# A change to a kernel

A Trainium2 kernel in raw Bass. Each change is traced through the code before it is run; then its result is given, and at the end why.

## The inputs

From the reference program:

~~~python
D_MODEL = 1024
BATCH = 1
SEQ = 1024
DEPTH = 1
MIX_WIDTH = D_MODEL
RWKV_WIDTH = MIX_WIDTH // 2
RWKV_HEAD_DIM = 64
RWKV_HEADS = RWKV_WIDTH // RWKV_HEAD_DIM
RWKV_DECAY_LORA = 64
RWKV_AAA_LORA = 64
RWKV_GATE_LORA = 128
RWKV_GN_EPS = 64e-5
GLA_WIDTH = MIX_WIDTH - RWKV_WIDTH
GLA_HEADS = 4
GLA_DV = GLA_WIDTH // GLA_HEADS
GLA_DK = GLA_DV // 2
GLA_KEY_WIDTH = GLA_HEADS * GLA_DK
GLA_GATE_LORA = 16
GLA_GATE_TEMP = 16.0
GLA_CHUNK = 64
CONV_WIDTH = 3
PLE_DIM = 256
D_FF = -(-8 * D_MODEL // (3 * 256)) * 256
NORM_EPS = 1e-6
RWKV_SPLITS = (RWKV_WIDTH, 2 * RWKV_WIDTH, 3 * RWKV_WIDTH,
               3 * RWKV_WIDTH + 2 * RWKV_DECAY_LORA,
               3 * RWKV_WIDTH + 2 * RWKV_DECAY_LORA + RWKV_AAA_LORA)
RWKV_IN_WIDTH = RWKV_SPLITS[-1] + RWKV_GATE_LORA
GLA_SPLITS = (2 * GLA_KEY_WIDTH + GLA_WIDTH, 2 * GLA_KEY_WIDTH + 2 * GLA_WIDTH)
GLA_IN_WIDTH = GLA_SPLITS[-1] + 2 * GLA_GATE_LORA
IN_WIDTH = RWKV_IN_WIDTH + GLA_IN_WIDTH
GRID_W = 64
def setup_inputs(seed=0):
    out = dict(first_inputs(seed))
    for name, value in second_inputs(seed + 1).items():
        if name != "x":
            out[name + "_2"] = value
    return out
def setup_inputs(seed=0):
    import zlib
    import numpy as np
    out = dict(_drawn_inputs(seed))
    spreads = {}
    factors = {'rwkv_ln_b': 5.857,
     'gla_a_up': 3.0,
     'ple_gate_b': 8.0,
     'ctx_2': 6.264,
     'c_ctx_2': 3.003,
     'b_ada_2': 3.407,
     'norm1_g_2': 8.0,
     'norm2_g_2': 22.074,
     'dw_bias_2': 36.919,
     'conv_ln_g_2': 51.803,
     'conv_ln_b_2': 47.371,
     'rpb_2': 25.1,
     'final_g_2': 21.769}
    for name, (base, spread) in spreads.items():
        noise = np.random.default_rng([zlib.crc32(name.encode()), seed]).standard_normal(out[name].shape)
        drawn = base * np.exp(spread * noise) if base else spread * noise
        out[name] = __import__('jax').numpy.asarray(drawn.astype(out[name].dtype))
    for name, factor in factors.items():
        out[name] = (out[name] * factor).astype(out[name].dtype)
    return out
~~~

## The kernel

This version passes the check below. Parts that the changes do not touch are left out, as marked.

~~~python
import math
from contextlib import ExitStack
import numpy as np
import concourse.bass as bass
from concourse import mybir
F32 = mybir.dt.float32
F32R = mybir.dt.float32r
ALU = mybir.AluOpType
ACTF = mybir.ActivationFunctionType
AX = mybir.AxisListType
PART = 128
TOK = 1024
HALF = 512
D = 1024
DC = D // PART
CH = 64
NBLK = TOK // PART
# ... lines 18 to 27 left out
CTX = 256
HEADS = 8
GRID = 64
# ... lines 31 to 52 left out
        ps, pq = pos[:, None], pos[None, :]
# ... lines 54 to 101 left out
class Count:
    real = False
    def __init__(self, nc, name, step):
        self.sem, self.step, self.n, self.at = nc.alloc_semaphore(name), step, 0, {}
    def one(self, *name):
        self.n += 1
        if name:
            self.at[name] = self.n
        return self.sem, self.step
# ... lines 111 to 123 left out
    def wait_ge(self, *marks):
        for counter, n in marks:
            if counter.real and n > self.seen.get(counter, 0):
                self.seen[counter] = n
                self.e.wait_ge(counter.sem, n * counter.step)
# ... lines 129 to 132 left out
def two(x):
    return x.rearrange("p (h t) -> p h t", h=2)
def half(h):
    return slice(h * HALF, (h + 1) * HALF)
def blk(n):
    return slice(n * PART, (n + 1) * PART)
# ... lines 139 to 147 left out
        self.rows, self.at, self.n = [], {}, 0
    def add(self, name, ap2d):
        self.at[name] = self.n
# ... lines 151 to 156 left out
class Kernel:
    def __init__(self, nc, ins, out):
# ... lines 159 to 162 left out
        self.dve = self.engine("dve", nc.vector)
        self.pool = self.engine("pool", nc.gpsimd)
# ... lines 165 to 171 stand in the diff
        self.ps = nc.alloc_psum_tensor("ps", [PART, 8, HALF], F32)
        self.room, self.made, self.also = 0, 0, {}
        self.dram = {}
        for n, shape in (("h", (PART, DC, TOK)), ("la", (NBLK, PART, 512)), ("sg", (2, NBLK + 1, PART, RW)), ("lo", (3, PART, TOK)),
                         ("nd", (2, LANES, PART, CH)), ("zd", (2, 8, 4, 2, 2, 16, 16)), ("v", (PART, 4, TOK)), ("y_gla", (PART, 4, TOK)),
                         ("rpb", (HEADS, RPB_R, GRID, PART))):
            self.dram[n] = nc.dram_tensor(f"{n}_dram", shape, F32, kind="Internal").ap()
# ... lines 179 to 182 left out
    def transfer(self, name):
        t = Count(self.nc, name, 16)
        self.counters.append(t)
        return t
    def sb(self, name, shape, dt=F32):
        n = 4
        for s in shape[1:]:
            n *= s
        self.made += 1
        t = self.nc.alloc_sbuf_tensor_at(f"{name}_{self.made}", shape, dt, offset=self.base + self.room)
        self.room += -(-n // 32) * 32
        assert self.base + self.room <= self.nc.sbuf_usable_end, (name, self.room)
        return t
    def meet(self, me, name, *more):
        me.at["end", name] = me.n
        if more:
            self.also[name] = more
        me.wait_ge(*(other["end", name] for other in self.engines), *self.also.get(name, ()))
    def col(self, name, k=0, rows=PART):
        at = self.cols_at[name] + k
        return self.cols[0:rows, at:at + 1]
# ... lines 204 to 218 left out
        for program in (self.sp_program, self.pe_program, self.act_program, self.dve_program, self.pool_program):
            program()
    def plan(self):
        i, sb = self.i, self.sb
# ... lines 223 to 236 left out
        c.add("c_2", i["c_2"].rearrange("a (n p) -> (a n) p", p=PART))
        c.add("c_ctx", i["c_ctx_2"].rearrange("(n p) -> n p", p=PART))
        self.columns, self.cols_at, self.nt = c, c.at, -(-c.n // PART)
        self.base = -(-self.nc.sbuf_base // 32) * 32
# ... lines 241 to 246 stand in the diff
        self.plan_block1()
        self.room = r0
# ... lines 249 to 254 stand in the diff
        self.A = sb("A1", [PART, DC, TOK])
        r2 = self.room
        self.x_row = sb("x_row", [PART, D])
        self.x_inv, self.x_tmp = sb("x_inv", [PART, TOK]), sb("x_tmp", [PART, 2, TOK])
        self.room = r2
# ... lines 260 to 267 left out
        self.room = r3
# ... lines 269 to 275 left out
        self.room = r3
        self.g_tmp = sb("g_tmp", [PART, 2, TOK])
        self.room = r2
        self.rkv = sb("r_rkv", [PART, 12, TOK])
        r4 = self.room
        self.rw = [sb(f"rw{s}", [PART, 2048]) for s in range(2)]
# ... lines 282 to 284 left out
        self.room = r4
# ... lines 286 to 290 left out
        self.room = r4
# ... lines 292 to 301 left out
        self.room = r0 + 4 * TOK * 4
        self.NM, self.BK = [sb("s_NM", [PART, LANES, 2, CH]) for k in range(3)], sb("s_BK", [PART, LANES, 2, CH])
        self.room = r2 + 8 * TOK * 4
        self.VT = sb("s_VT", [PART, NSUB, 4, CH])
        self.room = r4
        self.r_hones, self.r_hsel2, self.r_gup = sb("r_hones", [PART, PART]), sb("r_hsel", [PART, 2]), sb("r_gup", [PART, RW])
        self.r_sglo2, self.r_u1, self.r_u2, self.r_u3 = (sb(n, [PART, TOK]) for n in ("r_sglo", "r_u1", "r_u2", "r_u3"))
        self.room = r2
        self.ow = [sb(f"ow{s}", [PART, 2048]) for s in range(2)]
        self.an1 = sb("an_inv", [PART, TOK]), sb("an_tmp", [PART, 2, TOK])
        self.room = r1
        self.hn = [sb(n, [PART, DC, TOK], F32R) for n in ("hn_h", "hn_l")]
        self.act_g, self.act_h = sb("act_g", [PART, TOK]), sb("act_h", [PART, TOK])
        self.f1 = self.mlp_tiles(2)
        self.f1n = sb("f_inv", [PART, TOK]), sb("f_tmp", [PART, 2, TOK])
        self.room = r1
        self.B2 = sb("B1_again", [PART, DC, TOK])
        self.pw = [sb(f"pw{s}", [PART, 2048]) for s in range(2)]
        self.an2 = sb("an_inv", [PART, TOK]), sb("an_tmp", [PART, 2, TOK])
        self.ple_e = sb("ple_e", [PART, DC, TOK])
        self.pT, self.p_row = sb("pT", [PART, 2, TOK]), sb("p_row", [PART, NBLK, 256])
        self.ple_t = [sb("ple_t", [PART, TOK]) for n in range(2)]
    def mlp_tiles(self, nb):
        t = {}
        for name, cols, dt in (("uw", nb * D, F32), ("uh", nb * D, F32R), ("ul", nb * D, F32R), ("dw", D, F32), ("dh", D, F32R),
                               ("dl", D, F32R), ("hh", TOK, F32R), ("hl", TOK, F32R)):
            t[name] = [self.sb(name, [PART, cols], dt) for k in range(2)]
# ... lines 329 to 339 stand in the diff
        r3 = self.room
        self.b2n = sb("b2_inv", [PART, TOK]), sb("b2_tmp", [PART, 2, TOK])
        self.room = r3
        self.q, self.qr, self.kr = (sb(n, [PART, 4, TOK]) for n in ("b_q", "b_qr", "b_kr"))
        self.VV, self.kc, self.vc = sb("b_VV", [PART, ROWS - 1, RW]), sb("b_kc", [PART, 4, CTX]), sb("b_vc", [PART, 2, RW])
        self.bias = sb("a_bias", [PART, 4, RPB_R, GRID])
        r4 = self.room
        self.cw = [sb(f"cw{s}", [PART, 2048]) for s in range(2)]
        r5 = self.room
        self.hc, self.crow = sb("b_hc", [PART, DC, CTX]), sb("b_crow", [PART, 2, D])
        self.cn = sb("b_cinv", [PART, CTX]), sb("b_ctmp", [PART, 2, CTX])
        self.rp = sb("b_rp", [HEADS * RPB_R, PART])
        self.room = r5
        self.swap, self.cp = sb("b_swap", [PART, PART]), sb("b_cp", [PART, 4, TOK + TAPS - 1])
        self.room = r4
# ... lines 355 to 358 left out
        self.room = r3
        self.mw = [sb(f"mw{s}", [PART, 2048]) for s in range(2)]
        self.room = r2
        self.hx = [sb(n, [PART, DC, TOK], F32R) for n in ("hx2_h", "hx2_l")]
# ... lines 363 to 365 left out
        self.room = r2
        self.ln = sb("l_inv", [PART, TOK]), sb("l_tmp", [PART, 2, TOK])
        self.o_row = [sb("o_row", [PART, D]) for n in range(2)]
    def sp_program(self):
# ... lines 370 to 376 left out
        self.rwkv_scan_sp()
        self.rwkv_out_sp()
# ... lines 379 to 387 stand in the diff
        self.mlp2_sp()
        self.last_sp()
    def pe_program(self):
# ... lines 391 to 397 left out
        self.rwkv_scan_pe()
        self.rwkv_out_pe()
# ... lines 400 to 408 stand in the diff
        self.mlp2_pe()
        self.last_pe()
    def act_program(self):
# ... lines 412 to 418 left out
        self.rwkv_scan_act()
        self.rwkv_out_act()
# ... lines 421 to 429 stand in the diff
        self.mlp2_act()
        self.last_act()
    def dve_program(self):
# ... lines 433 to 440 left out
        self.rwkv_out_dve()
# ... lines 442 to 465 stand in the diff
        for g, (mats, kc, m, nb) in enumerate(groups):
            if g >= 2:
                sp.wait_ge(self.pe[tag, last[g - 2]])
            slot = slots[g % 2][:, 0:kc * nb * m].rearrange("p (c n) -> p c n", c=kc)
            wide = nb * m // len(mats)
# ... lines 471 to 476 stand in the diff
        for mats, kc, m, nb in groups:
# ... lines 478 to 484 stand in the diff
            slot = slots[g % 2][:, 0:kc * nb * m].rearrange("p (c n) -> p c n", c=kc)
            pe.wait_ge(self.t_w[g % 2][tag, "w", g])
            for b in range(nb):
                if j >= 2:
                    pe.wait_ge(evac(j - 2))
                for h in range(nh):
# ... lines 491 to 496 stand in the diff
        v, y, t = (self.st[:, k, 0:n] for k in range(3))
        dve.wait_ge(*sums)
# ... lines 499 to 509 left out
    def over_dve(self, tag, cols, tmp):
        dve = self.dve
        nb, heads = cols.shape[1], cols.shape[2]
        wide = tmp[:, 0:nb * PART].rearrange("p (b h w) -> p b h w", b=nb, h=heads)
        dve.c.tensor_copy(wide, cols.unsqueeze(3).to_broadcast([PART, nb, heads, PART // heads])).then_inc(*dve.one(tag, "wide"))
    def over_pe(self, tag, nb, tmp):
        pe = self.pe
        pe.wait_ge(self.dve[tag, "wide"])
        for t in range(nb):
            tr = pe.e.transpose(self.ps[:, 6 + t // 4, (t % 4) * PART:(t % 4 + 1) * PART], tmp[:, blk(t)], self.ident[:])
        tr.then_inc(*pe.one(tag, "over"))
    def token_sums_pe(self, src, sel, col, nb, *name):
        pe = self.pe
        for t in range(nb):
            mm = pe.e.matmul(self.ps[:, 4, col + 2 * t:col + 2 * t + 2], src[:, blk(t)], sel, start=True, stop=True)
        mm.then_inc(*pe.one(*name))
    def rms_act(self, tag, x, inv, tmp, n=DC, nb=NBLK, ready=()):
        act = self.act
        act.wait_ge(*ready)
        for c in range(n):
            if c >= 3:
                act.wait_ge(self.dve[tag, "add", c - 2])
            act.e.activation(inv if c == 0 else tmp[:, c % 2, :], x(c), ACTF.Square).then_inc(*act.one(tag, "sq", c))
        self.rsqrt_act(tag, 2 * nb)
        act.wait_ge(self.pe[tag, "over"])
        nh = -(-nb * PART // HALF)
        act.c.activation(inv.rearrange("p (h t) -> p h t", h=nh), self.ps[:, 6:6 + nh, 0:nb * PART // nh], ACTF.Copy).then_inc(*act.one(tag, "inv"))
    def rms_dve(self, tag, width, inv, tmp, n=DC, nb=NBLK, ready=()):
        dve = self.dve
        dve.wait_ge(*ready)
        for c in range(1, n):
            dve.wait_ge(self.act[tag, "sq", c], self.act[tag, "sq", 0])
            dve.c.tensor_tensor(inv, inv, tmp[:, c % 2, :], ALU.add).then_inc(*dve.one(tag, "add", c))
        self.rsqrt_dve(tag, 2 * nb, [self.pe[tag, "sums"]], ALU.mult, 1.0 / width, ALU.add, 1e-6)
        self.over_dve(tag, self.st[:, 1, 0:2 * nb].rearrange("p (b two) -> p b two", two=2)[:, :, 0:1], tmp[:, 0, :])
        dve.wait_ge(self.act[tag, "inv"])
    def rms_pe(self, tag, inv, tmp, n=DC, nb=NBLK):
        self.pe.wait_ge(self.dve[tag, "add", n - 1])
        self.token_sums_pe(inv, self.ones[:, 0:2], 0, nb, tag, "sums")
        self.over_pe(tag, nb, tmp[:, 0, :])
# ... lines 550 to 562 left out
        sp = self.sp
        sp.e.dma_start(self.ident[:], self.i["k_ident"]).then_inc(*self.t_misc.one("ident"))
        sp.wait_ge(self.dve["zeroed"])
        for at, k, src in self.columns.rows:
# ... lines 567 to 583 left out
        sp, x = self.sp, self.i["x"].rearrange("b (n p) c -> n p (b c)", p=PART)
# ... lines 585 to 591 left out
    def load_x_pe(self):
        pe = self.pe
        for t in range(NBLK):
# ... lines 595 to 597 left out
            for c in range(DC):
                tr = pe.e.transpose(self.ps[:, c // 4, (c % 4) * PART:(c % 4 + 1) * PART], self.x_row[:, blk(c)], self.ident[:])
# ... lines 600 to 605 left out
    def load_x_dve(self):
# ... lines 607 to 612 left out
        dve.wait_ge(self.t_h["x_kept"])
        self.normed_dve(lambda c: self.A[:, c, :], lambda c: self.A[:, c, :], self.x_inv[:], "norm_mix_pre")
        self.meet(dve, "load_x")
    def gla_groups(self):
        w = self.i["w_in"].rearrange("a k n -> (a k) n")
        return [([w[:, 1856 + 256 * g:2112 + 256 * g]], DC, PART, 2) for g in range(6)] + [([w[:, 3392:3424]], DC, 32, 1)]
    def gla_in_sp(self):
        sp, i = self.sp, self.i
        sp.wait_ge(self.dve["aup0"])
        for d in range(2):
# ... lines 623 to 641 stand in the diff
                if j >= 2:
                    act.wait_ge(self.dve["g_cv", j - 2])
                act.e.activation(two(self.g_zp[j % 2][:, 1:TOK + 1]), self.bank2(j), ACTF.Copy).then_inc(*act.one("g_read", j))
            elif j < 12:
                act.e.activation(two(self.g_gate[:, j - 8, :]), self.bank2(j), ACTF.Silu).then_inc(*act.one("g_read", j))
            else:
                act.e.activation(two(self.g_alo[:]), self.bank2(j, 32), ACTF.Copy).then_inc(*act.one("g_read", j))
            if 1 <= j < 9:
                act.wait_ge(self.dve["g_cv", j - 1])
                act.e.activation(self.g_qkv[:, j - 1, :], self.g_cv[(j - 1) % 2][:], ACTF.Silu).then_inc(*act.one("g_qkv", j - 1))
# ... lines 652 to 659 left out
    def gla_in_dve(self):
# ... lines 661 to 665 left out
        for n in range(8):
            z, o = self.g_zp[n % 2], self.g_cv[n % 2]
            dve.wait_ge(self.act["g_read", n])
            if n >= 2:
                dve.wait_ge(self.act["g_qkv", n - 2])
            dve.c.tensor_scalar(o[:], z[:, 0:TOK], self.col("conv", n), None, ALU.mult).then_inc(*dve.one())
            dve.c.scalar_tensor_tensor(out=o[:], in0=z[:, 1:TOK + 1], scalar=self.col("conv", n + 8), in1=o[:], op0=ALU.mult, op1=ALU.add) \
# ... lines 673 to 678 stand in the diff
            dve.wait_ge(self.pe["g_la", 4 * n + 3])
# ... lines 680 to 687 left out
        sp, i = self.sp, self.i
# ... lines 689 to 699 left out
    def gla_scan_pe(self):
        pe, act, dve, pool, ps = self.pe, self.act, self.dve, self.pool, self.ps
        pe.wait_ge(self.t_misc["gmask"], dve["gla0"], pool["Kb0"])
        for t in range(NBLK):
# ... lines 704 to 706 left out
            for d in range(2):
                for pr in range(2):
                    for s in range(2):
                        mm = pe.e.matmul(ps[:, 4 * d + 2 * pr + s, :], self.g_lat[:, d, blk(pr)], self.gsum[:, d, 1 + 4 * s:5 + 4 * s, :],
# ... lines 711 to 742 left out
        pe, act, dve, ps = self.pe, self.act, self.dve, self.ps
# ... lines 744 to 774 left out
    def gla_scan_pool(self):
        pe, act, dve, pool = self.pe, self.act, self.dve, self.pool
        L = [slice(0, 2), slice(2, 4)]
        pool.e.memset(self.g_Kb[:], 0.0).then_inc(*pool.one("Kb0"))
        pool.wait_ge(dve["gla0"], pool["Kb0"])
        for t in range(NBLK):
            for sub in range(2):
                where = self.gla_where(t, sub)
                for d in range(2):
                    tok, u = where[d]
                    W, eu = slice(tok, tok + CH), self.g_E[:, L[d], :, u * CH:(u + 1) * CH]
                    pool.wait_ge(act["E", t, d, 1])
                    if sub or t:
                        pool.wait_ge(pe["oo", t - 1 + sub, 1 - sub, d])
                    for H in H01:
                        pool.e.tensor_tensor(self.g_Kb[H, L[d], GLEV, H], self.g_qkv[H, 2:4, W], eu[H, :, GLEV + 1], ALU.mult) \
                            .then_inc(*pool.one("ke", t, sub, d))
                    for H in H01:
                        pool.e.tensor_tensor(self.g_Qe[H, L[d], H], self.g_qkv[H, 0:2, W], eu[H, :, GLEV], ALU.mult) \
                            .then_inc(*pool.one("qe", t, sub, d))
        self.meet(pool, "gla_scan")
    def gla_scan_dve(self):
        pe, act, dve, ps = self.pe, self.act, self.dve, self.ps
# ... lines 798 to 865 left out
    def rwkv_groups(self):
        w = self.i["w_in"].rearrange("a k n -> (a k) n")
        return [([w[:, 256 * g:256 * g + 256]], DC, PART, 2) for g in range(6)] + \
            [([w[:, 1536:1664]], DC, PART, 1), ([w[:, 1664:1728]], DC, CH, 1), ([w[:, 1728:1856]], DC, PART, 1)]
    def rwkv_dst(self, j):
        if j < 12:
            return self.rkv[:, j, :], self.col("mu", j), PART
        return ((self.r_wlo[:], self.col("mu", 12), PART), (self.r_alo[:], self.col("mu_a", 0, CH), CH),
                (self.r_sglo[:], self.col("mu_g"), PART))[j - 12]
# ... lines 875 to 888 stand in the diff
        for j in range(15):
# ... lines 890 to 893 left out
            act.e.activation(two(self.r_zp[j % 2][0:rows, 1:TOK + 1]), self.bank2(j, rows), ACTF.Copy).then_inc(*act.one("r_read", j))
# ... lines 895 to 898 left out
    def rwkv_in_dve(self):
# ... lines 900 to 903 left out
        for j in range(15):
            dst, mu, rows = self.rwkv_dst(j)
            z, s = self.r_zp[j % 2], self.r_sh[j % 2]
            dve.wait_ge(self.act["r_read", j])
            dve.c.tensor_tensor(s[0:rows], z[0:rows, 0:TOK], z[0:rows, 2:TOK + 2], ALU.add).then_inc(*dve.one())
            dve.c.scalar_tensor_tensor(out=s[0:rows], in0=s[0:rows], scalar=0.5, in1=z[0:rows, 1:TOK + 1], op0=ALU.mult, op1=ALU.subtract) \
# ... lines 910 to 915 stand in the diff
        sp.e.dma_start(self.dram["v"], self.rkv[:, 8:12, :]).then_inc(*self.t_keep.one("v"))
        for dst, src in ((self.r_wlo2[:], self.dram["lo"][0]), (self.r_alo2[:], self.dram["lo"][1, 0:CH]), (self.r_hsel[:], i["k_head_sel"]),
                         (self.r_aup[:], i["rwkv_a_up"][0])):
            sp.e.dma_start(dst, src).then_inc(*self.t_misc.one())
        sp.wait_ge(self.dve["wup0"])
        for d in range(2):
            sp.e.dma_start(self.r_wup[CH * d:CH * d + CH, d, :], i["rwkv_w_up"][0, d]).then_inc(*self.t_misc.one())
            sp.e.dma_start(self.r_w0[:, d, :], i["rwkv_w0"][0, d:d + 1, :].to_broadcast([PART, RW])).then_inc(*self.t_misc.one("r_small"))
# ... lines 924 to 930 left out
    def rwkv_prep_pe(self):
        pe, ps = self.pe, self.ps
        pe.wait_ge(self.t_misc["r_small"])
        for n in range(NBLK):
            if n >= 2:
                pe.wait_ge(self.dve["sg", n - 2])
            for d in range(2):
                mm = pe.e.matmul(ps[:, 2 * (n % 2) + d, :], self.r_wlo2[:, blk(n)], self.r_wup[:, d, :], start=True, stop=True)
# ... lines 939 to 994 left out
        sp, i, sg, pe, dve = self.sp, self.i, self.dram["sg"], self.pe, self.dve
# ... lines 996 to 1024 left out
    def hb(self, d, b, at=0):
# ... lines 1026 to 1045 left out
        pe, act, dve, ps = self.pe, self.act, self.dve, self.ps
# ... lines 1047 to 1137 left out
        pe, act, dve, ps = self.pe, self.act, self.dve, self.ps
# ... lines 1139 to 1169 left out
    def rwkv_scan_pool(self):
        pool = self.pool
        for x in (self.S[0][:], self.B[:, 0:4, :], self.ZZ[0][:], self.ZZ[1][:]):
            pool.e.memset(x, 0.0).then_inc(*pool.one())
        self.meet(pool, "rwkv_const")
        self.meet(pool, "rwkv_scan")
    def substitute_dve(self, n):
# ... lines 1177 to 1181 left out
        N, Z = self.N16[:, 0], self.Z16[:, 0, 1]
# ... lines 1183 to 1195 left out
        pe, act, dve, ps = self.pe, self.act, self.dve, self.ps
# ... lines 1197 to 1265 left out
        sp, i = self.sp, self.i
# ... lines 1267 to 1299 left out
        pe, dve, ps = self.pe, self.dve, self.ps
# ... lines 1301 to 1324 left out
    def wide_groups(self, name, kc=DC):
        w = self.i[name][0]
        return [([w[:, 256 * g:256 * g + 256]], kc, PART, 2) for g in range(4)]
    def mix1_sp(self):
        sp = self.sp
# ... lines 1330 to 1348 left out
        sp, act, dve = self.sp, self.act, self.dve
# ... lines 1350 to 1370 left out
        pe, act, dve, ps = self.pe, self.act, self.dve, self.ps
# ... lines 1372 to 1473 left out
        sp, i = self.sp, self.i
# ... lines 1475 to 1496 left out
    def ffn_dve(self):
# ... lines 1498 to 1509 left out
        def finish(g):
# ... lines 1511 to 1513 left out
            dve.c.tensor_tensor(two(self.act_h[:]), two(self.act_g[:]), self.ps[:, 2:4, :], ALU.mult).then_inc(*dve.one("f", "hid", g))
# ... lines 1515 to 1517 left out
        self.meet(dve, "ffn")
    def ple_sp(self):
# ... lines 1520 to 1531 stand in the diff
        pe.wait_ge(self.t_misc["p"], self.act["n3", "inv"])
        for c in range(2):
            for t in range(NBLK):
                tr = pe.e.transpose(self.ps[:, 4 + 2 * c + t // 4, (t % 4) * PART:(t % 4 + 1) * PART], self.p_row[:, t, blk(c)], self.ident[:])
# ... lines 1536 to 1543 stand in the diff
        act, pe = self.act, self.pe
        self.rms_act("n3", lambda c: self.B[:, c, :], self.an2[0][:], self.an2[1])
        for c in range(2):
            act.wait_ge(pe["p_t", c])
            act.e.activation(two(self.pT[:, c, :]), self.ps[:, 4 + 2 * c:6 + 2 * c, :], ACTF.Copy).then_inc(*act.one("p_t", c))
# ... lines 1549 to 1593 stand in the diff
            act.wait_ge(self.dve[tag, "mul", c])
            act.e.activation(dst(c), dst(c), ACTF.Identity, bias=self.mod[:, shift + c, who:who + 1]).then_inc(*act.one(tag, "mod", c))
    def modulated_dve(self, tag, dst, x, inv, gain):
        dve = self.dve
# ... lines 1598 to 1617 stand in the diff
    def values_sp(self, tag, free):
        sp, w = self.sp, self.i["w_in_2"][0]
        sp.wait_ge(*free)
        for s in range(2):
            sp.e.dma_start(self.cw[s][:].rearrange("p (c n) -> p c n", c=DC), w[:, 1024 + 256 * s:1280 + 256 * s].rearrange("(c p) n -> p c n", p=PART)) \
                .then_inc(*self.t_w[s].one(tag, "w"))
    def values_pe(self, tag, x, n):
# ... lines 1625 to 1627 left out
        for s in range(2):
            w = self.cw[s][:].rearrange("p (c n) -> p c n", c=DC)
            for k in range(DC):
                mm = pe.e.matmul(self.ps[:, n % 2, 256 * s:256 * s + 256], x[:, k, blk(n)], w[:, k, :], start=(k == 0), stop=(k == DC - 1))
        mm.then_inc(*pe.one(tag, n))
    def values_act(self, tag, dst, n):
# ... lines 1634 to 1681 stand in the diff
    def qk_groups(self):
        w = self.i["w_in_2"][0]
        return [([w[:, 256 * g:256 * g + 256]], DC, PART, 2) for g in range(4)]
    def mixers2_sp(self):
        sp, i = self.sp, self.i
        for t, n in ((self.swap[:], "k_swap"), (self.Y[:, 2, :], "k_rope_cos"), (self.Y[:, 3, :], "k_rope_sin")):
            sp.e.dma_start(t, i[n]).then_inc(*self.t_misc.one("rope"))
# ... lines 1689 to 1691 left out
        for h in range(HEADS):
            src = bass.AP(tensor=self.dram["rpb"].tensor, offset=h * RPB_R * GRID * PART + GRID - 1,
                          ap=[[PART - 1, GRID], [GRID * PART, RPB_R], [1, GRID]])
            H = (h % 2) * 64
# ... lines 1696 to 1700 left out
    def mixers2_pe(self):
        pe, ps = self.pe, self.ps
# ... lines 1703 to 1707 left out
        for n in range(NBLK):
            if n == NBLK // 2:
                pe.wait_ge(self.dve["ln_sum"])
                for h in range(2):
                    mm = pe.e.matmul(ps[:, 6 + h, :], self.ones[:], self.qr[:, 0, half(h)], start=True, stop=True)
# ... lines 1713 to 1753 left out
        act, pe, dve, ps = self.act, self.pe, self.dve, self.ps
# ... lines 1755 to 1805 left out
        sp = self.sp
# ... lines 1807 to 1810 left out
        pe, act, dve, ps = self.pe, self.act, self.dve, self.ps
# ... lines 1812 to 1863 left out
        pe, act, dve, ps = self.pe, self.act, self.dve, self.ps
# ... lines 1865 to 1910 left out
        pe, act, dve, ps = self.pe, self.act, self.dve, self.ps
# ... lines 1912 to 1961 left out
        sp = self.sp
# ... lines 1963 to 2026 left out
        sp, out = self.sp, self.out.rearrange("b (n p) c -> n p (b c)", p=PART)
# ... lines 2028 to 2073 left out
~~~

## The check

Each version is built for the chip and then run in the instruction-level simulator with its race detector on. The run must end, and the outputs must be finite and agree with the reference within bounds. A version can fail by a data race, a semaphore race, a deadlock, NaN or inf, wrong values, a read of memory that it has not written, or a refusal by the build. The simulator fills memory that was never written with NaN and refuses most reads of bytes that still belong to an earlier tile.

## Change 1, to the kernel above

~~~diff
--- before.py
+++ after.py
@@ -165,7 +165,7 @@
         self.sp = self.engine("sp", nc.sync)
         self.engines = (self.pe, self.act, self.dve, self.pool, self.sp)
         self.t_misc, self.t_h, self.t_st, self.t_in = (self.transfer(n) for n in ("t_misc", "t_h", "t_st", "t_in"))
-        self.t_n, self.t_z, self.t_keep = (self.transfer(n) for n in ("t_n", "t_z", "t_keep"))
+        self.t_n, self.t_z, self.t_keep, self.t_a = (self.transfer(n) for n in ("t_n", "t_z", "t_keep", "t_a"))
         self.t_w = [self.transfer(f"t_w{n}") for n in range(2)]
         self.t_d = [self.transfer(f"t_d{n}") for n in range(2)]
         self.t_out = [self.transfer(f"t_out{n}") for n in range(2)]
@@ -241,6 +241,7 @@
         self.cols = sb("cols", [PART, self.nt * PART])
         self.ident, self.ones = sb("ident", [PART, PART]), sb("ones", [PART, PART])
         self.st = sb("small", [PART, 3, 64])
+        self.mod, self.gain, self.cc = sb("mod", [PART, 48, 2]), sb("gain", [PART, 3, DC]), sb("cc", [PART, DC, 2])
         r0 = self.room
         self.rows = sb("rows", [PART, self.nt, PART])
         self.room = r0
@@ -249,6 +250,10 @@
         self.plan_block2()
     def plan_block1(self):
         sb = self.sb
+        r0 = self.room
+        self.room = self.nc.sbuf_usable_end // 32 * 32 - self.base - 16 * TOK
+        self.aw, self.a_x, self.a_c = [sb("aw", [PART, HALF]) for k in range(4)], [sb("a_x", [PART, HALF]) for k in range(2)], [sb("a_c", [PART, HALF]) for k in range(2)]
+        self.room = r0
         r0 = self.room
         self.B = sb("B1", [PART, DC, TOK])
         r1 = self.room
@@ -329,11 +334,6 @@
         return t
     def plan_block2(self):
         sb = self.sb
-        self.mod, self.gain = sb("mod", [PART, 48, 2]), sb("gain", [PART, 3, DC])
-        r1 = self.room
-        self.aw = [sb(f"aw{s}", [PART, 4096]) for s in range(2)]
-        self.cc = sb("cc", [PART, DC, 2])
-        self.room = r1
         self.A2 = sb("A2", [PART, DC, TOK])
         r2 = self.room
         self.Y = sb("Y2", [PART, DC, TOK])
@@ -379,9 +379,7 @@
         self.mix1_sp()
         self.ffn_sp()
         self.ple_sp()
-        self.ada_sp()
         self.in2_sp()
-        self.ctx_sp()
         self.mixers2_sp()
         self.attention_sp()
         self.mix2_sp()
@@ -400,9 +398,7 @@
         self.mix1_pe()
         self.ffn_pe()
         self.ple_pe()
-        self.ada_pe()
         self.in2_pe()
-        self.ctx_pe()
         self.mixers2_pe()
         self.attention_pe()
         self.mix2_pe()
@@ -421,9 +417,7 @@
         self.mix1_act()
         self.ffn_act()
         self.ple_act()
-        self.ada_act()
         self.in2_act()
-        self.ctx_act()
         self.mixers2_act()
         self.attention_act()
         self.mix2_act()
@@ -442,24 +436,29 @@
         self.mix1_dve()
         self.ffn_dve()
         self.ple_dve()
-        self.ada_dve()
         self.in2_dve()
-        self.ctx_dve()
         self.mixers2_dve()
         self.attention_dve()
         self.mix2_dve()
         self.mlp2_dve()
         self.last_dve()
     def pool_program(self):
-        for name in ("setup", "load_x", "gla_in"):
+        self.meet(self.pool, "setup")
+        self.meet(self.pool, "load_x")
+        self.pool.wait_ge(self.act["cc"])
+        for q in range(48):
+            self.ada_pool(q)
+        self.meet(self.pool, "gla_in")
+        self.gla_scan_pool()
+        self.meet(self.pool, "gla_out")
+        for q in range(48, 96):
+            self.ada_pool(q)
+        self.meet(self.pool, "rwkv_in")
+        self.meet(self.pool, "rwkv_prep")
+        self.rwkv_scan_pool()
+        for name in ("rwkv_out", "mix1", "ffn", "ple", "in2", "mixers2", "attention", "mix2", "mlp2"):
             self.meet(self.pool, name)
-        self.gla_scan_pool()
-        for name in ("gla_out", "rwkv_in", "rwkv_prep"):
-            self.meet(self.pool, name)
-        self.rwkv_scan_pool()
-        for name in ("rwkv_out", "mix1", "ffn", "ple", "ada", "in2", "ctx", "mixers2", "attention", "mix2", "mlp2"):
-            self.meet(self.pool, name)
-    def gemm_sp(self, tag, slots, groups, free):
+    def gemm_sp(self, tag, slots, groups, free, after=lambda g: None):
         sp = self.sp
         sp.wait_ge(*free)
         last = self.last_blocks(groups)
@@ -471,6 +470,7 @@
             for b, w in enumerate(mats):
                 sp.e.dma_start(slot[:, :, b * wide:(b + 1) * wide], w.rearrange("(c p) n -> p c n", p=PART)) \
                     .then_inc(*self.t_w[g % 2].one(tag, "w", g))
+            after(g)
     @staticmethod
     def last_blocks(groups):
         last, n = [], -1
@@ -478,7 +478,7 @@
             n += nb
             last.append(n)
         return last
-    def gemm_pe(self, tag, slots, groups, rhs, evac, tokens=TOK):
+    def gemm_pe(self, tag, slots, groups, rhs, evac, tokens=TOK, after=lambda j: None):
         pe, ps = self.pe, self.ps
         nh, tw, j = -(-tokens // HALF), min(tokens, HALF), 0
         for g, (mats, kc, m, nb) in enumerate(groups):
@@ -491,6 +491,7 @@
                     for k in range(kc):
                         mm = pe.e.matmul(ps[0:m, 2 * (j % 2) + h, 0:tw], slot[:, k, b * m:(b + 1) * m], rhs(k, h), start=(k == 0), stop=(k == kc - 1))
                 mm.then_inc(*pe.one(tag, j))
+                after(j)
                 j += 1
     def rsqrt_dve(self, tag, n, sums, op0, c0, op1=None, c1=None):
         dve = self.dve
@@ -623,19 +624,23 @@
             sp.e.dma_start(self.g_aup[16 * d:16 * d + 16, 256 * d:256 * d + 256], i["gla_a_up"][0, d]).then_inc(*self.t_misc.one())
             sp.e.dma_start(self.g_ab[:, 256 * d:256 * d + 256], i["gla_a_b"][0, d:d + 1, :].to_broadcast([PART, 256])) \
                 .then_inc(*self.t_misc.one("g_ab"))
-        self.gemm_sp("g", self.w, self.gla_groups(), [])
+        self.gemm_sp("g", self.w, self.gla_groups(), [], lambda g: [self.ada_load_sp(q) for q in range(8 * g, 8 * g + 8) if q < 48])
         sp.wait_ge(self.dve["la", 1])
         sp.e.dma_start(self.dram["la"].rearrange("n p c -> p n c"), self.g_la[:]).then_inc(*self.t_misc.one("la"))
         self.meet(sp, "gla_in", self.t_misc["la"])
     def gla_in_pe(self):
         pe = self.pe
-        self.gemm_pe("g", self.w, self.gla_groups(), lambda k, h: self.A[:, k, half(h)], lambda j: self.act["g_read", j])
+        self.gemm_pe("g", self.w, self.gla_groups(), lambda k, h: self.A[:, k, half(h)], lambda j: self.act["g_read", j],
+                     after=lambda j: self.ada_sum_pe((j - 4) // 2) if j >= 4 and j % 2 == 0 else None)
+        self.ada_sum_pe(5)
         pe.wait_ge(self.act["g_read", 12], self.act["g_read", 11], self.t_misc["g_ab"])
         for n in range(NBLK):
             pe.e.matmul(self.ps[:, n, :], self.g_alo[:, blk(n)], self.g_aup[:], start=True, stop=True).then_inc(*pe.one("g_la", n))
         self.meet(pe, "gla_in")
     def gla_in_act(self):
-        act = self.act
+        act, at = self.act, self.cols_at
+        act.e.activation(self.cc[:, :, 0], self.cols[:, at["c_2"]:at["c_2"] + DC], ACTF.Silu).then_inc(*act.one())
+        act.e.activation(self.cc[:, :, 1], self.cols[:, at["c_ctx"]:at["c_ctx"] + DC], ACTF.Silu).then_inc(*act.one("cc"))
         for j in range(13):
             act.wait_ge(self.pe["g", j])
             if j < 8:
@@ -673,6 +678,10 @@
                 .then_inc(*dve.one())
             dve.c.scalar_tensor_tensor(out=o[:], in0=z[:, 2:TOK + 2], scalar=self.col("conv", n + 16), in1=o[:], op0=ALU.mult, op1=ALU.add) \
                 .then_inc(*dve.one("g_cv", n))
+            if n >= 5:
+                self.ada_bias_dve(n - 5)
+        for g in range(3, 6):
+            self.ada_bias_dve(g)
         hs, la, lb = (slice(0, NBLK // 2), slice(NBLK // 2, NBLK)), self.g_la, self.g_lb
         dve.wait_ge(self.t_misc["g_ab"])
         for n, h in enumerate(hs):
@@ -875,14 +884,15 @@
     def rwkv_in_sp(self):
         sp = self.sp
         sp.e.dma_start(self.dram["y_gla"], self.B[:, 4:8, :]).then_inc(*self.t_keep.one("y_gla"))
-        self.gemm_sp("r", self.rw, self.rwkv_groups(), [])
+        self.gemm_sp("r", self.rw, self.rwkv_groups(), [], lambda g: [self.ada_load_sp(48 + q) for q in range(7 * g, 7 * g + 7) if q < 48])
         sp.wait_ge(self.act["r_wlo"], self.dve["r_sh", 13], self.act["r_sglo"])
         sp.e.dma_start(self.dram["lo"][0], self.r_wlo[:]).then_inc(*self.t_st.one())
         sp.e.dma_start(self.dram["lo"][1, 0:CH], self.r_alo[:]).then_inc(*self.t_st.one())
         sp.e.dma_start(self.dram["lo"][2], self.r_sglo[:]).then_inc(*self.t_st.one("lo"))
         self.meet(sp, "rwkv_in", self.t_st["lo"])
     def rwkv_in_pe(self):
-        self.gemm_pe("r", self.rw, self.rwkv_groups(), lambda k, h: self.A[:, k, half(h)], lambda j: self.act["r_read", j])
+        self.gemm_pe("r", self.rw, self.rwkv_groups(), lambda k, h: self.A[:, k, half(h)], lambda j: self.act["r_read", j],
+                     after=lambda j: self.ada_sum_pe(6 + (j - 4) // 2) if j >= 4 and j % 2 == 0 else None)
         self.meet(self.pe, "rwkv_in")
     def rwkv_in_act(self):
         act = self.act
@@ -910,6 +920,10 @@
                 .then_inc(*dve.one())
             dve.c.scalar_tensor_tensor(out=dst, in0=s[0:rows], scalar=mu, in1=z[0:rows, 1:TOK + 1], op0=ALU.mult, op1=ALU.add) \
                 .then_inc(*dve.one("r_sh", j))
+            if j >= 5 and j % 2:
+                self.ada_bias_dve(6 + (j - 5) // 2)
+        self.ada_bias_dve(11)
+        self.ada_gain_dve()
         self.meet(dve, "rwkv_in")
     def rwkv_prep_sp(self):
         sp, i, sg = self.sp, self.i, self.dram["sg"]
@@ -1520,12 +1534,15 @@
         sp = self.sp
         sp.e.dma_start(self.B2[:], self.dram["h"]).then_inc(*self.t_h.one("h1_back"))
         sp.e.dma_start(self.p_row[:], self.i["p"].rearrange("a b (n p) c -> p (a b n) c", p=PART)).then_inc(*self.t_misc.one("p"))
+        sp.e.dma_start(self.crow[:], self.i["ctx_2"].rearrange("a (n p) c -> p (a n) c", p=PART)).then_inc(*self.t_misc.one("ctx"))
         self.gemm_sp("pp", self.pw, self.wide_groups("ple_proj", 2), [])
         sp.wait_ge(self.pe["pp", 7])
         self.gemm_sp("pg", self.pw, self.wide_groups("ple_gate"), [])
+        self.gemm_sp("kc", self.cw, self.kc_groups(), [])
+        self.values_sp("vc", [self.pe["kc", 3]])
         sp.wait_ge(self.dve["n4", "h", DC - 1])
         sp.e.dma_start(self.dram["h"], self.B2[:]).then_inc(*self.t_h.one("h3"))
-        self.meet(sp, "ple", self.t_h["h3"])
+        self.meet(sp, "ple")
     def ple_pe(self):
         pe = self.pe
         self.rms_pe("n3", self.an2[0][:], self.an2[1])
@@ -1536,8 +1553,16 @@
             tr.then_inc(*pe.one("p_t", c))
         pe.wait_ge(self.act["p_t", 1])
         self.gemm_pe("pp", self.pw, self.wide_groups("ple_proj", 2), lambda k, h: self.pT[:, k, half(h)], lambda j: self.act["pp", j])
-        pe.wait_ge(self.act["pp", 7], self.dve["n3", "h", DC - 1])
-        self.gemm_pe("pg", self.pw, self.wide_groups("ple_gate"), lambda k, h: self.B2[:, k, half(h)], lambda j: self.act["pg", j])
+        pe.wait_ge(self.act["pp", 7], self.t_misc["ctx"])
+        for c in range(DC):
+            for n in range(2):
+                tr = pe.e.transpose(self.ps[:, c // 2, (c % 2) * 256 + n * PART:(c % 2) * 256 + (n + 1) * PART], self.crow[:, n, blk(c)], self.ident[:])
+        tr.then_inc(*pe.one("ctx_t"))
+        pe.wait_ge(self.act["hc"], self.dve["n3", "h", DC - 1])
+        self.gemm_pe("pg", self.pw, self.wide_groups("ple_gate"), lambda k, h: self.B2[:, k, half(h)], lambda j: self.act["pg", j],
+                     after=lambda j: self.rms_pe("n6", self.cn[0][:], self.cn[1], nb=2) if j == 3 else None)
+        pe.wait_ge(self.act["hc", "mod", DC - 1], self.act["pg", 7])
+        self.gemm_pe("kc", self.cw, self.kc_groups(), lambda k, h: self.hc[:, k, :], lambda j: self.act["kc", j], tokens=CTX)
         self.rms_pe("n4", self.an2[0][:], self.an2[1])
         self.meet(pe, "ple")
     def ple_act(self):
@@ -1549,45 +1574,70 @@
         for j in range(8):
             act.wait_ge(pe["pp", j])
             act.e.activation(two(self.ple_e[:, j, :]), self.bank2(j), ACTF.Copy).then_inc(*act.one("pp", j))
+        act.wait_ge(pe["ctx_t"])
+        act.e.activation(self.hc[:].rearrange("p (b c) t -> p b (c t)", b=4), self.ps[:, 0:4, :], ACTF.Copy).then_inc(*act.one("hc"))
         for j in range(8):
+            if j == 2:
+                self.rms_act("n6", lambda c: self.hc[:, c, :], self.cn[0][:], self.cn[1], nb=2, ready=[act["hc"]])
+            if j == 6:
+                self.modulated_act("hc", lambda c: self.hc[:, c, :], 0, 1)
             act.wait_ge(pe["pg", j])
             if j >= 2:
                 act.wait_ge(self.dve["pg", j - 2])
             act.e.activation(two(self.ple_t[j % 2][:]), self.bank2(j), ACTF.Sigmoid, bias=self.col("ple_gate_b", j)).then_inc(*act.one("pg", j))
+        act.wait_ge(self.dve["pg", 7])
+        for j in range(4):
+            act.wait_ge(pe["kc", j])
+            act.e.activation(self.kc[:, j, :], self.ps[:, 2 * (j % 2), 0:CTX], ACTF.Copy).then_inc(*act.one("kc", j))
         self.rms_act("n4", lambda c: self.B[:, c, :], self.an2[0][:], self.an2[1], ready=[self.dve["pg", 7]])
         self.meet(act, "ple")
     def ple_dve(self):
         dve = self.dve
         self.add_normed_dve("n3", self.B, "norm_ffn_post", self.B2, self.an2[0][:], self.an2[1], [self.t_h["h1_back"]])
         for j in range(8):
+            if j == 2:
+                self.rms_dve("n6", D, self.cn[0][:], self.cn[1], nb=2, ready=[self.act["hc"]])
+                self.modulated_dve("hc", lambda c: self.hc[:, c, :], lambda c: self.hc[:, c, :], self.cn[0][:], 1)
             dve.wait_ge(self.act["pg", j])
             dve.c.tensor_tensor(self.B[:, j, :], self.ple_t[j % 2][:], self.ple_e[:, j, :], ALU.mult).then_inc(*dve.one("pg", j))
         self.add_normed_dve("n4", self.B, "norm_ple", self.B2, self.an2[0][:], self.an2[1], [])
         self.meet(dve, "ple")
-    def ada_groups(self):
-        w = self.i["w_ada_2"][0]
-        return [([w[:, 512 * g:512 * g + 512]], DC, PART, 4) for g in range(12)]
-    def ada_sp(self):
-        self.gemm_sp("a", self.aw, self.ada_groups(), [])
-        self.meet(self.sp, "ada")
-    def ada_pe(self):
-        self.pe.wait_ge(self.act["cc"])
-        self.gemm_pe("a", self.aw, self.ada_groups(), lambda k, h: self.cc[:, k, :], lambda j: self.dve["a", j], tokens=2)
-        self.meet(self.pe, "ada")
-    def ada_act(self):
-        act, at = self.act, self.cols_at
-        act.e.activation(self.cc[:, :, 0], self.cols[:, at["c_2"]:at["c_2"] + DC], ACTF.Silu).then_inc(*act.one())
-        act.e.activation(self.cc[:, :, 1], self.cols[:, at["c_ctx"]:at["c_ctx"] + DC], ACTF.Silu).then_inc(*act.one("cc"))
-        self.meet(act, "ada")
-    def ada_dve(self):
+    def ada_load_sp(self, q):
+        sp = self.sp
+        if q >= 4:
+            sp.wait_ge(self.pool["ada", q - 4])
+        sp.e.dma_start(self.aw[q % 4][:], self.i["w_ada_2"][0, blk(q % DC), HALF * (q // DC):HALF * (q // DC + 1)]).then_inc(*self.t_a.one("aw", q))
+    def ada_pool(self, q):
+        pool, g, k = self.pool, q // DC, q % DC
+        pool.wait_ge(self.t_a["aw", q])
+        for who, acc in ((0, self.a_x[g % 2]), (1, self.a_c[g % 2]))[0:2 if g < 4 else 1]:
+            if k:
+                pool.c.scalar_tensor_tensor(out=acc[:], in0=self.aw[q % 4][:], scalar=self.cc[:, k, who:who + 1], in1=acc[:], op0=ALU.mult, op1=ALU.add) \
+                    .then_inc(*pool.one("ada", q))
+            else:
+                if g >= 2:
+                    pool.wait_ge(self.pe["ada", g - 2])
+                pool.c.tensor_scalar(acc[:], self.aw[q % 4][:], self.cc[:, k, who:who + 1], None, ALU.mult).then_inc(*pool.one("ada", q))
+    def ada_sum_pe(self, g):
+        pe = self.pe
+        pe.wait_ge(self.pool["ada", DC * g + DC - 1])
+        if g:
+            pe.wait_ge(self.dve["ada", g - 1])
+        for who, acc in ((0, self.a_x[g % 2]), (1, self.a_c[g % 2]))[0:2 if g < 4 else 1]:
+            for b in range(4):
+                mm = pe.e.matmul(self.ps[:, 5, 8 * who + 2 * b:8 * who + 2 * b + 2], acc[:, blk(b)], self.ones[:, 0:2], start=True, stop=True)
+        mm.then_inc(*pe.one("ada", g))
+    def ada_bias_dve(self, g):
+        dve, b_ada = self.dve, self.cols_at["b_ada_2"] + 4 * g
+        dve.wait_ge(self.pe["ada", g])
+        for who in range(2 if g < 4 else 1):
+            sums = self.ps[:, 5, 8 * who:8 * who + 8].rearrange("p (b two) -> p b two", two=2)[:, :, 0]
+            dve.e.tensor_tensor(self.mod[:, 4 * g:4 * g + 4, who], sums, self.cols[:, b_ada:b_ada + 4], ALU.add).then_inc(*dve.one("ada", g))
+    def ada_gain_dve(self):
         dve, at = self.dve, self.cols_at
-        for j in range(48):
-            dve.wait_ge(self.pe["a", j])
-            dve.e.tensor_scalar(self.mod[:, j, :], self.ps[:, 2 * (j % 2), 0:2], self.col("b_ada_2", j), None, ALU.add).then_inc(*dve.one("a", j))
         for k, (g, sc, who) in enumerate((("norm1_g_2", 8, 0), ("norm1_g_2", 8, 1), ("norm2_g_2", 32, 0))):
             dve.c.scalar_tensor_tensor(out=self.gain[:, k, :], in0=self.mod[:, sc:sc + DC, who], scalar=1.0, in1=self.cols[:, at[g]:at[g] + DC],
                                        op0=ALU.add, op1=ALU.mult).then_inc(*dve.one("gain", k))
-        self.meet(dve, "ada")
     def modulated_act(self, tag, dst, shift, who):
         act = self.act
         for c in range(DC):
@@ -1598,20 +1648,6 @@
         for c in range(DC):
             dve.e.scalar_tensor_tensor(out=dst(c), in0=x(c), scalar=self.gain[:, gain, c:c + 1], in1=inv, op0=ALU.mult, op1=ALU.mult) \
                 .then_inc(*dve.one(tag, "mul", c))
-    def in2_sp(self):
-        self.sp.e.dma_start(self.Y[:], self.dram["h"]).then_inc(*self.t_h.one("h3_a"))
-        self.meet(self.sp, "in2")
-    def in2_pe(self):
-        self.rms_pe("n5", self.b2n[0][:], self.b2n[1])
-        self.meet(self.pe, "in2")
-    def in2_act(self):
-        self.rms_act("n5", lambda c: self.Y[:, c, :], self.b2n[0][:], self.b2n[1], ready=[self.t_h["h3_a"]])
-        self.modulated_act("hx", lambda c: self.A2[:, c, :], 0, 0)
-        self.meet(self.act, "in2")
-    def in2_dve(self):
-        self.rms_dve("n5", D, self.b2n[0][:], self.b2n[1], ready=[self.t_h["h3_a"]])
-        self.modulated_dve("hx", lambda c: self.A2[:, c, :], lambda c: self.Y[:, c, :], self.b2n[0][:], 0)
-        self.meet(self.dve, "in2")
     def kc_groups(self):
         w = self.i["w_in_2"][0]
         return [([w[:, 512 + 256 * g:768 + 256 * g]], DC, PART, 2) for g in range(2)]
@@ -1634,48 +1670,33 @@
         act = self.act
         act.wait_ge(self.pe[tag, n])
         act.e.activation(dst, self.ps[:, n % 2, :], ACTF.Copy).then_inc(*act.one(tag, n))
-    def ctx_sp(self):
+    def in2_sp(self):
         sp, i = self.sp, self.i
-        sp.e.dma_start(self.crow[:], i["ctx_2"].rearrange("a (n p) c -> p (a n) c", p=PART)).then_inc(*self.t_misc.one("ctx"))
         sp.wait_ge(self.dve["rp0"])
         sp.e.dma_start(self.rp[:, 48:48 + RPB_C], i["rpb_2"].rearrange("a h r c -> (a h r) c")).then_inc(*self.t_st.one("rp"))
         sp.wait_ge(self.t_st["rp"])
         sp.e.dma_start(self.dram["rpb"].rearrange("h r q c -> (h r) q c"), rep(self.rp[:], GRID)).then_inc(*self.t_st.one("rpb"))
-        self.gemm_sp("kc", self.cw, self.kc_groups(), [])
-        self.values_sp("vc", [self.pe["kc", 3]])
-        self.meet(sp, "ctx", self.t_st["rpb"])
-    def ctx_pe(self):
+        self.meet(sp, "in2", self.t_st["rpb"], self.t_h["h3"])
+    def in2_pe(self):
         pe = self.pe
-        pe.wait_ge(self.t_misc["ctx"])
-        for c in range(DC):
-            for n in range(2):
-                tr = pe.e.transpose(self.ps[:, c // 2, (c % 2) * 256 + n * PART:(c % 2) * 256 + (n + 1) * PART], self.crow[:, n, blk(c)], self.ident[:])
-        tr.then_inc(*pe.one("ctx_t"))
-        self.rms_pe("n6", self.cn[0][:], self.cn[1], nb=2)
-        pe.wait_ge(self.act["hc", "mod", DC - 1])
-        self.gemm_pe("kc", self.cw, self.kc_groups(), lambda k, h: self.hc[:, k, :], lambda j: self.act["kc", j], tokens=CTX)
-        pe.wait_ge(self.act["kc", 3], self.t_w[0]["vc", "w"], self.t_w[1]["vc", "w"])
+        pe.wait_ge(self.t_w[0]["vc", "w"], self.t_w[1]["vc", "w"])
         for n in range(2):
             self.values_pe("vc", self.hc, n)
-        self.meet(pe, "ctx")
-    def ctx_act(self):
+        self.rms_pe("n5", self.b2n[0][:], self.b2n[1])
+        self.meet(pe, "in2")
+    def in2_act(self):
         act = self.act
-        act.wait_ge(self.pe["ctx_t"])
-        act.e.activation(self.hc[:].rearrange("p (b c) t -> p b (c t)", b=4), self.ps[:, 0:4, :], ACTF.Copy).then_inc(*act.one("hc"))
-        self.rms_act("n6", lambda c: self.hc[:, c, :], self.cn[0][:], self.cn[1], nb=2, ready=[act["hc"]])
-        self.modulated_act("hc", lambda c: self.hc[:, c, :], 0, 1)
-        for j in range(4):
-            act.wait_ge(self.pe["kc", j])
-            act.e.activation(self.kc[:, j, :], self.ps[:, 2 * (j % 2), 0:CTX], ACTF.Copy).then_inc(*act.one("kc", j))
+        self.rms_act("n5", lambda c: self.Y[:, c, :], self.b2n[0][:], self.b2n[1])
+        self.modulated_act("hx", lambda c: self.A2[:, c, :], 0, 0)
         for n in range(2):
             self.values_act("vc", self.vc[:, n, :], n)
-        self.meet(act, "ctx")
-    def ctx_dve(self):
+        self.meet(act, "in2")
+    def in2_dve(self):
         dve = self.dve
         dve.e.memset(self.rp[:], 0.0).then_inc(*dve.one("rp0"))
-        self.rms_dve("n6", D, self.cn[0][:], self.cn[1], nb=2, ready=[self.act["hc"]])
-        self.modulated_dve("hc", lambda c: self.hc[:, c, :], lambda c: self.hc[:, c, :], self.cn[0][:], 1)
-        self.meet(dve, "ctx")
+        self.rms_dve("n5", D, self.b2n[0][:], self.b2n[1])
+        self.modulated_dve("hx", lambda c: self.A2[:, c, :], lambda c: self.Y[:, c, :], self.b2n[0][:], 0)
+        self.meet(dve, "in2")
     def glu_groups(self):
         w = self.i["w_in_2"][0]
         return [([w[:, 2048 + PART * g:2176 + PART * g], w[:, 1536 + PART * g:1664 + PART * g]], DC, PART, 2) for g in range(4)]
~~~

### Trace

1. Hunks in order.
   - A transfer counter `t_a` is added.
   - `mod`, `gain` and `cc` move to permanent tiles. `aw` (4), `a_x` (2) and `a_c` (2), each 2048 bytes per partition, go into the top 16 KiB of SBUF. Block 2's copies are dropped.
   - The `ada` and `ctx` phases leave all five programs. Pool gains 96 `ada_pool` calls.
   - `gemm_sp` and `gemm_pe` gain `after` hooks.
   - `gla_in` and `rwkv_in` gain `ada_load_sp`, `ada_sum_pe` (bank 5) and `ada_bias_dve`; `rwkv_in` also gains `ada_gain_dve`.
   - `ple` gains the `crow` load on `t_misc`, the context transposes, `n6`, and the kc product.
   - `in2` reads `B2` through the `h3` store, takes over `rp` and the `vc` products, and keeps `n5`.

2. Phase names: `meet` waits on `other["end", name]` of every engine. "ada" and "ctx" vanish from sp, pe, act, dve and pool alike, and "in2" stays in all. Pool still meets each remaining name, in order. No orphan barrier remains.

3. Space: eight tiles of 512 floats make 8 × 2048 = 16384 bytes, which equals `16 * TOK`. The region ends at or below `sbuf_usable_end`. Whether another block-1 tile reaches it during `gla_in` or `rwkv_in` depends on lines left out.

4. Do the loads and sums of `gla_in` deadlock?
   - After g=0, sp loads q=0..7; q=4 waits for pool q=0. Pool waits for `act["cc"]`, issued first in `gla_in_act`.
   - After g=2, sp loads q=16..23; q=20 waits for pool 16, which waits for `pe["ada", 0]`. PE gives that after j=4, whose weights are group 2, already loaded.
   - `ada_sum_pe(1)` at j=6 waits for `dve["ada", 0]`, issued after `g_cv` 5, which needs `g_read` 5. Those come from j=5.
   - At the end, j=12 needs group 6's weights. They follow q=40..47; q=44 waits for pool 40, hence `pe["ada", 3]` at j=10, in group 5, loaded earlier.

   No cycle.

5. The same question for `rwkv_in`, seven loads per group. Sum 6 at j=4 (group 2) needs local q=7, loaded after g=1. Sum 8 at j=8 (group 4) needs local 23, loaded after g=3. Sum 11 at j=14 (group 8) needs local 47, loaded after g=6. DVE's bias 6 follows j=5, before PE's sum 7 at j=6. No cycle here either.

6. Are the increments of `t_a` separable? The loader writes
   `if q >= 4: sp.wait_ge(self.pool["ada", q - 4])`
   and then
   `sp.e.dma_start(self.aw[q % 4][:], ...).then_inc(*self.t_a.one("aw", q))`.
   So q=0, 1, 2, 3 are issued back to back, all on the one semaphore `t_a`. Pool waits with `pool.wait_ge(self.t_a["aw", q])`: for q=0 the value is 1 × 16 = 16. With four transfers in flight, the semaphore can reach 16 from partial increments of q=0 to q=3, or from q=1 alone.

   The Trainium skill's DMA page warns of exactly this: each transfer's engines post their own +1, completion is not FIFO per issuing engine, and two DMAs in flight sharing one semaphore can pass the earlier one's wait; it prescribes one semaphore per in-flight slot. Could a later line separate them? The guard for q=4 needs pool's q=0, which already passed through the ambiguous wait. In the middle, at q=20, sp waits for pool 16, so 17, 18, 19 and 20 may be in flight while pool waits for 17's value, 18 × 16 = 288. Last, q=95 can be in flight with 92 to 94. Nothing closes it.

7. Does the older code offer contrast? `t_w`, `t_d` and `t_out` are pairs, and `gemm_sp` waits for `self.pe[tag, last[g - 2]]` before reusing `t_w[g % 2]`, so one group per semaphore is in flight. The four-slot `aw` ring has one counter only, so it lacks that separation.

8. A second instance in `ple_sp`: `.one("p")` on `t_misc` is followed at once by `.one("ctx")`. PE waits for `t_misc["p"]` before transposing `p_row`, with the ctx transfer possibly in flight. Its increments can help meet the p wait.

9. Bank 5 in `gla_in`: PE runs `ada_sum_pe(5)`, then
   `pe.wait_ge(self.act["g_read", 12], self.act["g_read", 11], self.t_misc["g_ab"])`,
   then eight matmuls into `ps[:, n, :]`. n=5 overwrites bank 5. DVE reads bank 5 in `ada_bias_dve(5)` after `pe["ada", 5]`. Does PE wait for `dve["ada", 5]`? `ada_sum_pe(5)` waits only for `dve["ada", 4]`. ACT's `g_read` 12 knows no later DVE mark than bias 2, through PE's sum 3, which precedes biases 3 to 5 on DVE. So the DVE read and the PE write are unordered. Four or five wide fp32 matmuls usually give DVE time, but no semaphore orders the pair. This is a second fault, met at the end of `gla_in`.

10. Operands: `ada_pool` touches only SBUF on Pool; `ada_sum_pe` writes PSUM from PE; `ada_bias_dve` reads one PSUM operand. Only groups 0 to 3 compute `who` = 1, covering `mod` columns 0 to 15, and the context norm uses shift 0 and scale 8 only. `cc` is written by ACT before `act["cc"]`, with `cols` ready since setup. Nothing unwritten shows here. `n6` uses bank 4 for sums and banks 6 and 7 for the turn, clear of the `pg` gemm's banks 0 to 3.

11. Forecast: values would be sound on a kind schedule, so the faults are of ordering. The shared `t_a` is met first: pool's very first wait, for 16, can be met by any of four transfers in flight. The unordered bank 5 access comes later, so a data race is the second candidate, should the detector treat transfers of one queue as ordered. A semaphore race is expected first.

Verdict before the run: it fails with a semaphore race (chance of passing: 7 in 100).

### Result

The version was refused by the build.

~~~text
ValueError: I-26379: Engine Pool is invalid for TensorScalarPtr instruction. Must be DVE. A scalar_tensor_tensor runs only on the Vector engine (DVE), and the compiler refuses the program. Use nc.vector.scalar_tensor_tensor
  line 211, in block2: self.programs(True)
  line 220, in programs: program()
  line 450, in pool_program: self.ada_pool(q)
  line 1615, in ada_pool: pool.c.scalar_tensor_tensor(out=acc[:], in0=self.aw[q % 4][:], scalar=self.cc[:, k, who:who + 1], in1=acc[:], op0=ALU.mult, op1=ALU.add) \
~~~

## Trying a fix

The build refuses `pool.c.scalar_tensor_tensor` in `ada_pool`, an instruction confined to DVE. `pool_program` reaches line 450; q=0 takes the `tensor_scalar` branch, and q=1, with k=1, the refused one. The change's accumulation line set it off. Pool must multiply into scratch, then add. Moving the work to DVE would abandon the change's purpose. One of four `aw` tiles becomes scratch, keeping eight tiles in 16384 bytes; ring distances become three. Hidden ordering faults are mended too: `t_a` needs a counter per slot; bank 5 must await `dve["ada", 5]`; the p wait must count ctx as well. In `ple_sp`, kc loads also reuse `t_w` while pg groups 2 and 3 may be in flight, so they must follow PE's pg 6, issued after both waits.

~~~diff
--- before.py
+++ after.py
@@ -166,5 +166,6 @@
         self.engines = (self.pe, self.act, self.dve, self.pool, self.sp)
         self.t_misc, self.t_h, self.t_st, self.t_in = (self.transfer(n) for n in ("t_misc", "t_h", "t_st", "t_in"))
-        self.t_n, self.t_z, self.t_keep, self.t_a = (self.transfer(n) for n in ("t_n", "t_z", "t_keep", "t_a"))
+        self.t_n, self.t_z, self.t_keep = (self.transfer(n) for n in ("t_n", "t_z", "t_keep"))
+        self.t_a = [self.transfer(f"t_a{n}") for n in range(3)]
         self.t_w = [self.transfer(f"t_w{n}") for n in range(2)]
         self.t_d = [self.transfer(f"t_d{n}") for n in range(2)]
@@ -253,5 +254,6 @@
         r0 = self.room
         self.room = self.nc.sbuf_usable_end // 32 * 32 - self.base - 16 * TOK
-        self.aw, self.a_x, self.a_c = [sb("aw", [PART, HALF]) for k in range(4)], [sb("a_x", [PART, HALF]) for k in range(2)], [sb("a_c", [PART, HALF]) for k in range(2)]
+        self.aw, self.a_x, self.a_c = [sb("aw", [PART, HALF]) for k in range(3)], [sb("a_x", [PART, HALF]) for k in range(2)], [sb("a_c", [PART, HALF]) for k in range(2)]
+        self.a_t = sb("a_t", [PART, HALF])
         self.room = r0
         r0 = self.room
@@ -634,5 +636,5 @@
                      after=lambda j: self.ada_sum_pe((j - 4) // 2) if j >= 4 and j % 2 == 0 else None)
         self.ada_sum_pe(5)
-        pe.wait_ge(self.act["g_read", 12], self.act["g_read", 11], self.t_misc["g_ab"])
+        pe.wait_ge(self.act["g_read", 12], self.act["g_read", 11], self.t_misc["g_ab"], self.dve["ada", 5])
         for n in range(NBLK):
             pe.e.matmul(self.ps[:, n, :], self.g_alo[:, blk(n)], self.g_aup[:], start=True, stop=True).then_inc(*pe.one("g_la", n))
@@ -1539,5 +1541,5 @@
         sp.wait_ge(self.pe["pp", 7])
         self.gemm_sp("pg", self.pw, self.wide_groups("ple_gate"), [])
-        self.gemm_sp("kc", self.cw, self.kc_groups(), [])
+        self.gemm_sp("kc", self.cw, self.kc_groups(), [self.pe["pg", 6]])
         self.values_sp("vc", [self.pe["kc", 3]])
         sp.wait_ge(self.dve["n4", "h", DC - 1])
@@ -1547,5 +1549,5 @@
         pe = self.pe
         self.rms_pe("n3", self.an2[0][:], self.an2[1])
-        pe.wait_ge(self.t_misc["p"], self.act["n3", "inv"])
+        pe.wait_ge(self.t_misc["ctx"], self.act["n3", "inv"])
         for c in range(2):
             for t in range(NBLK):
@@ -1605,18 +1607,18 @@
     def ada_load_sp(self, q):
         sp = self.sp
-        if q >= 4:
-            sp.wait_ge(self.pool["ada", q - 4])
-        sp.e.dma_start(self.aw[q % 4][:], self.i["w_ada_2"][0, blk(q % DC), HALF * (q // DC):HALF * (q // DC + 1)]).then_inc(*self.t_a.one("aw", q))
+        if q >= 3:
+            sp.wait_ge(self.pool["ada", q - 3])
+        sp.e.dma_start(self.aw[q % 3][:], self.i["w_ada_2"][0, blk(q % DC), HALF * (q // DC):HALF * (q // DC + 1)]).then_inc(*self.t_a[q % 3].one("aw", q))
     def ada_pool(self, q):
         pool, g, k = self.pool, q // DC, q % DC
-        pool.wait_ge(self.t_a["aw", q])
+        pool.wait_ge(self.t_a[q % 3]["aw", q])
         for who, acc in ((0, self.a_x[g % 2]), (1, self.a_c[g % 2]))[0:2 if g < 4 else 1]:
             if k:
-                pool.c.scalar_tensor_tensor(out=acc[:], in0=self.aw[q % 4][:], scalar=self.cc[:, k, who:who + 1], in1=acc[:], op0=ALU.mult, op1=ALU.add) \
-                    .then_inc(*pool.one("ada", q))
+                pool.c.tensor_scalar(self.a_t[:], self.aw[q % 3][:], self.cc[:, k, who:who + 1], None, ALU.mult).then_inc(*pool.one())
+                pool.c.tensor_tensor(acc[:], acc[:], self.a_t[:], ALU.add).then_inc(*pool.one("ada", q))
             else:
                 if g >= 2:
                     pool.wait_ge(self.pe["ada", g - 2])
-                pool.c.tensor_scalar(acc[:], self.aw[q % 4][:], self.cc[:, k, who:who + 1], None, ALU.mult).then_inc(*pool.one("ada", q))
+                pool.c.tensor_scalar(acc[:], self.aw[q % 3][:], self.cc[:, k, who:who + 1], None, ALU.mult).then_inc(*pool.one("ada", q))
     def ada_sum_pe(self, g):
         pe = self.pe
~~~

The builder already accepted Pool's `tensor_scalar` at q=0, and `gla_scan_pool` uses `tensor_tensor`, so the refusal should go. The space total is unchanged, and three slots still let each hook finish on sums whose weights are loaded. Each new wait points to earlier work. The risks are overlap of the top 16 KiB or the early context tiles with unseen tiles, another semaphore overlap in `ple`, and `pool.c` likely, but not visibly, waiting for its predecessor. Chance of passing: 66 in 100.

The patched version read memory that it had not written, or went out of bounds.

~~~text
RuntimeError: Attempt to read data for sbuf tensor Y2_155_203 (id: 160) accessed memory that's potentially conflicting with
  - B1_again_144_192 (line 193, 
~~~

### A second try, on top of the first

The first fault is gone: the build passed and the simulator ran as far as in2, where a fault that the refusal hid now shows. The message, cut after "(line 193,", refuses a read of `Y2_155_203`, whose bytes belong to `B1_again_144_192`, that is `B2`. Both blocks begin at the same r0 and place one 32 KiB tile first, so `Y` and `B2` cover the same bytes. The change dropped `dma_start(self.Y[:], self.dram["h"])`, the write that gave the bytes to `Y`, yet `rms_act("n5", ...)` and `modulated_dve("hx", ...)` still read `self.Y`. Both readers must name `B2`, which `n4` wrote. Restoring the load would undo the intended reuse. `mixers2_sp` overwrites rows 2 and 3 of `Y` afterwards, so later phases likely reload h rather than rely on `Y`.

~~~diff
--- before.py
+++ after.py
@@ -1689,5 +1689,5 @@
     def in2_act(self):
         act = self.act
-        self.rms_act("n5", lambda c: self.Y[:, c, :], self.b2n[0][:], self.b2n[1])
+        self.rms_act("n5", lambda c: self.B2[:, c, :], self.b2n[0][:], self.b2n[1])
         self.modulated_act("hx", lambda c: self.A2[:, c, :], 0, 0)
         for n in range(2):
@@ -1698,5 +1698,5 @@
         dve.e.memset(self.rp[:], 0.0).then_inc(*dve.one("rp0"))
         self.rms_dve("n5", D, self.b2n[0][:], self.b2n[1])
-        self.modulated_dve("hx", lambda c: self.A2[:, c, :], lambda c: self.Y[:, c, :], self.b2n[0][:], 0)
+        self.modulated_dve("hx", lambda c: self.A2[:, c, :], lambda c: self.B2[:, c, :], self.b2n[0][:], 0)
         self.meet(dve, "in2")
     def glu_groups(self):
~~~

`B2` holds the result of `n4`, and the ple meeting orders its writes before both reads. The h3 store only reads it, and `A2`, `b2n` and `rp` lie outside its bytes, so ownership should stay with `B2` until the rope loads, after the in2 meeting. No count or space changes. What remains is an unseen later reader of `Y` that expects h, or another ordering or ownership fault after in2. Chance of passing: 77 in 100.

The patched version passed the check.

The run confirms the last patch: both readers now name `B2`, and the full check passes; the patched version was not run on a chip. It cures the faults for the check. "likely reload h" guessed at left-out lines. That no unseen tile in use at the same time overlaps the top 16 KiB or the early context tiles, and that `pool.c` waits for its predecessor, also rest on left-out lines; the check reported no fault from either. Given up are the fourth `aw` slot, the kc loads' overlap with `pg` until block 6, and PE's `p_row` transposes before ctx lands. The bank 5 wait also holds banks 0 to 4. No run tested the ordering hunks alone.

## Why change 1 failed

Two rules decide, both given by the tools' messages: the first stopped this version, and the second showed once the refusal was gone. A `scalar_tensor_tensor` runs only on DVE; before the change Pool's printed compute calls were `memset` and `tensor_tensor`. In the simulator, most reads must name the tile that last wrote the bytes, even where another tile has the same address and the values are right; the removed load of `Y` from `self.dram["h"]` met this rule before the change.

On a chip. The build refuses this version, so no program exists and nothing reaches a chip.

The trace in hindsight. Step 10 fell short at "`ada_pool` touches only SBUF on Pool". The sentence is true, but the step checked only the memory but not whether Pool has the operation, and the forecast then ranked only ordering faults. In the printed code every other `scalar_tensor_tensor` is called through `dve`. That contrast marked the new call as one to check, though `tensor_scalar` on Pool was new as well and stays in the patched version.

Step 1 missed the second fault: it says that `in2` "reads `B2` through the `h3` store". The code reads `Y`, the old load is gone, and the store is only waited for at the end of the phase. Step 10's "Nothing unwritten shows here" passed over it too, and so did step 11's "values would be sound on a kind schedule". Step 10 also names banks 6 and 7 for the turn of `n6`; with `nb=2` it uses bank 6 only, which is still clear of banks 0 to 3. Comparing the tile names of writer and reader would have shown it.

The ordering findings never ran in the failing version, so no run shows them as its failures. The patched version gives each of three slots its own counter, as the DMA page's rule of one semaphore per in-flight slot asks. It has PE wait for ctx, whose count includes p, before the `p_row` transposes, and for `self.dve["ada", 5]` before the eight matmuls. Step 9's reasoning about bias 5 holds, since `ada_sum_pe(5)` itself waits only for bias 4.

Step 7 was false as well: its claim of one group in flight per semaphore fails between `gemm_sp` calls. In `ple_sp` the `"kc"` call had `[]` as its `free`, so its group 0 could be issued on `t_w[0]` while group 2 of `"pg"` was still in flight there. The wait for `self.pe["pg", 6]` follows the loads of both last `"pg"` groups.

To carry over. When a change moves work to Pool, check each operation called there against what Pool accepts, not only whether its operands are in SBUF; `scalar_tensor_tensor` on Pool is refused by the build. When it drops a load, check that each reader names the tile that was written, not one that merely shares its address.
